# A change to a kernel

A Trainium2 kernel in raw Bass for eight cores. Each change is traced through the code before it is run; then its result is given, and at the end why.

## The inputs

From the reference program:

~~~python
D_MODEL = 1024
BATCH = 8
SEQ = 2048
DEPTH = 1
HEAD_DIM = 64
N_HEADS_A = 8
N_KV_A = 2
N_HEADS_B = 8
N_KV_B = 2
WIDTH_A = N_HEADS_A * HEAD_DIM
WIDTH_B = N_HEADS_B * HEAD_DIM
MIX_WIDTH = WIDTH_A + WIDTH_B
KV_A = N_KV_A * HEAD_DIM
KV_B = N_KV_B * HEAD_DIM
SPLIT_SIZES = (WIDTH_A, KV_A, KV_A, WIDTH_A, WIDTH_B, KV_B, KV_B, WIDTH_B)
IN_COLS = sum(SPLIT_SIZES)
Q_BLOCK = 128
WINDOW = 128
GRID_W = 64
ROPE_THETA = 10000.0
N_BUCKETS = 32
MAX_DISTANCE = 128
EPS = 1e-6
MASK_VALUE = -1e30
def setup_inputs(seed: int = 0) -> dict:
    key = jax.random.key(seed)
    ks = jax.random.split(key, 14)
    f32 = jnp.float32
    x = jax.random.normal(ks[0], (BATCH, SEQ, D_MODEL), f32)
    c = jax.random.normal(ks[1], (BATCH, D_MODEL), f32)
    w_ada = jax.random.normal(ks[2], (DEPTH, D_MODEL, 3 * D_MODEL), f32) * (0.3 * D_MODEL ** -0.5)
    b_ada = jax.random.normal(ks[3], (DEPTH, 3 * D_MODEL), f32) * 0.01
    g_pre = 1.0 + 0.05 * jax.random.normal(ks[4], (DEPTH, D_MODEL), f32)
    g_post = 1.0 + 0.05 * jax.random.normal(ks[5], (DEPTH, D_MODEL), f32)
    w_in = jax.random.normal(ks[6], (DEPTH, D_MODEL, IN_COLS), f32) * D_MODEL ** -0.5
    qn_a = 1.0 + 0.05 * jax.random.normal(ks[7], (DEPTH, HEAD_DIM), f32)
    kn_a = 1.0 + 0.05 * jax.random.normal(ks[8], (DEPTH, HEAD_DIM), f32)
    sink_b = jax.random.normal(ks[9], (DEPTH, N_HEADS_B), f32)
    w_out = jax.random.normal(ks[10], (DEPTH, MIX_WIDTH, D_MODEL), f32) * MIX_WIDTH ** -0.5
    rel_table = jax.random.normal(ks[11], (N_BUCKETS, N_HEADS_B), f32) * 0.5
    return {"x": x, "c": c, "w_ada": w_ada, "b_ada": b_ada, "g_pre": g_pre,
            "g_post": g_post, "w_in": w_in, "qn_a": qn_a, "kn_a": kn_a,
            "sink_b": sink_b, "w_out": w_out, "rel_table": rel_table}
~~~

## The kernel

This version passes the check below. Parts that the changes do not touch are left out, as marked.

~~~python
import contextlib
import numpy as np
import concourse.bass as bass
import concourse.mybir as mybir
from concourse.bass_utils import run_bass_kernel_spmd
F32 = mybir.dt.float32
BF16 = mybir.dt.bfloat16
AF = mybir.ActivationFunctionType
ALU = mybir.AluOpType
AX = mybir.AxisListType
S = 2048
D = 1024
NT = 16
KC = 8
EPS = 1e-6
N_CORES = 8
def _t5_bucket(rel):
    nb = 16
    max_exact = 8
    ret = (rel > 0).astype(np.int32) * nb
    n = np.abs(rel)
    nf = np.maximum(n, max_exact).astype(np.float32)
    large = max_exact + (np.log(nf / np.float32(max_exact)) / np.float32(np.log(128 / max_exact)) * np.float32(nb - max_exact)).astype(np.int32)
    large = np.minimum(large, nb - 1)
    return ret + np.where(n < max_exact, n, large)
def _constants():
# ... lines 27 to 34 left out
    rope = np.tile(np.concatenate([cos_a, cos_b, sin_a, sin_b], axis=1), (4, 1)).astype(np.float32)
# ... lines 36 to 46 left out
def build_program():
    nc = bass.Bass("TRN2", target_bir_lowering=False)
    def din(name, shape):
        return nc.dram_tensor(name, list(shape), F32, kind="ExternalInput").ap()
# ... lines 51 to 69 left out
    out_d = nc.dram_tensor("out", [S, D], F32, kind="ExternalOutput").ap()
    row_t = nc.dram_tensor("row", [8, 512], F32, kind="Internal")
    scr_t = nc.dram_tensor("scr", [8, 128, 512], F32, kind="Internal")
    scr_d = scr_t.ap()
    wada_v = wada_d.rearrange("c p (k n) -> c p k n", k=8)
    wcol_v = wcol_d.rearrange("c p (k n) -> c p k n", k=8)
    wout_v = wout_d.rearrange("(kc p) n -> p kc n", p=128)
    x_v = x_d.rearrange("(b p) d -> b p d", p=128)
    out_v = out_d.rearrange("(b p) d -> b p d", p=128)
    with contextlib.ExitStack() as stack:
        TOTAL_WORDS = 52880
        big = stack.enter_context(nc.sbuf_tensor("big", [128, TOTAL_WORDS], F32))
        psum = stack.enter_context(nc.psum_tensor("psum", [128, 8, 512], F32))
        def sem(name):
            return stack.enter_context(nc.semaphore(name))
        off = [0]
        def region(words):
            o = off[0]
            off[0] += words
            return o
# ... lines 90 to 103 left out
        def f32v(o, n, parts=slice(0, 128)):
            return big[parts, o:o + n]
        def bf16v(o, nwords, parts=slice(0, 128)):
            return big[parts, o:o + nwords].bitcast(BF16)
        hT = bf16v(o_hT, 8192).rearrange("p (k t) -> p k t", k=8)
        GT = bf16v(o_G, 8192).rearrange("p (k t) -> p k t", k=8)
        QKA = bf16v(o_QKA, 5120).rearrange("p (k t) -> p k t", k=5)
        QB = bf16v(o_QB, 4096).rearrange("p (k t) -> p k t", k=4)
        KB = bf16v(o_KB, 1024)
        V = bf16v(o_V, 2048).rearrange("p (b d) -> p b d", b=16)
        BT = f32v(o_BT, 3072).rearrange("p (h j) -> p h j", h=8)
        GG = f32v(o_GG, 1024)
        Wqkv = bf16v(o_W, 3584).rearrange("p (k n) -> p k n", k=8)
        wslot = [bf16v(o_W + i * 512, 512).rearrange("p (k n) -> p k n", k=8) for i in range(12)]
        woslot = [bf16v(o_W + i * 512, 512) for i in range(12)]
        wgate = bf16v(o_W + 7 * 512, 2048).rearrange("p (k n) -> p k n", k=8)
        grow = big[0:1, o_W + 2560:o_W + 3584]
        SLOT_KB, SLOT_QB, SLOT_GB = 7, (8, 9, 10, 11), (0, 1, 2, 3)
        SLOT_GA = (4, 5, 6, 4)
        SLOT_WO = (0, 1, 2, 3, 5, 6, 7, 8)
        sm = [o_SM]
        def small(words):
            o = sm[0]
            sm[0] += words
            return o
        cbf = bf16v(small(192), 192)
        ident_bf, sel_q, sel_k = cbf[:, 0:128], cbf[:, 128:256], cbf[:, 256:384]
        ones_bf = bf16v(small(32), 32)
# ... lines 132 to 144 left out
        ropec = f32v(small(192), 192)
        sinkb = f32v(small(8), 8)
        nsink = f32v(small(8), 8)
        nm = f32v(small(128), 128)
        den = f32v(small(128), 128)
        es = f32v(small(128), 128)
# ... lines 151 to 154 left out
        NXT = len(xt)
# ... lines 156 to 169 left out
        PT = [bf16v(o_A + i * 512, 512).rearrange("p (u q) -> p u q", u=2) for i in range(4)]
        Os = f32v(o_A + 2048, 512)
        Rs = f32v(o_A + 2560, 512)
        etmp = [f32v(o_A + 3072 + i * 512, 512) for i in range(2)]
        xg = [f32v(o_X + i * 512, 512) for i in range(2)]
        s4 = [f32v(o_B + i * 1536, 1536).rearrange("p (h j) -> p h j", h=4) for i in range(2)]
        P4 = [bf16v(o_B + 3072 + i * 768, 768).rearrange("p (h j) -> p h j", h=4) for i in range(2)]
        PTB = [bf16v(o_B + 4608 + i * 1536, 1536).rearrange("p (b q) -> p b q", b=24) for i in range(2)]
        ytile = [f32v(o_QKA + i * 1024, 1024) for i in range(3)]
        xr = [f32v(o_QB + i * 1024, 1024) for i in range(3)]
        junk5 = PT[0]
        def bank(b, parts=slice(0, 128)):
            return psum[parts, b, :]
        def bank_bf(b):
            return psum[:, b, :].bitcast(BF16)
        def t_bank(nt, f):
            return (0, 1, 4, 5)[f] if nt == 0 else f % 2
        lo, hi = slice(0, 64), slice(64, 128)
# ... lines 188 to 195 left out
        d_slot = [sem(f"d_slot{i}") for i in range(12)]
        d_wo = [sem(f"d_wo{i}") for i in range(8)]
        d_shuf = [sem(f"d_shuf{i}") for i in range(12)]
        d_ptb = [sem(f"d_ptb{i}") for i in range(2)]
        d_xr = [sem(f"d_xr{i}") for i in range(3)]
        d_out = [sem(f"d_out{i}") for i in range(3)]
        s_init, s_cexp, s_cact, s_mod, s_a1 = sem("s_init"), sem("s_cexp"), sem("s_cact"), sem("s_mod"), sem("s_a1")
# ... lines 203 to 207 left out
        s_qk, s_exp, s_pv, s_apc, s_ap = sem("s_qk"), sem("s_exp"), sem("s_pv"), sem("s_apc"), sem("s_ap")
        s_f, s_fev, s_tanh, s_gt = sem("s_f"), sem("s_fev"), sem("s_tanh"), sem("s_gt")
        s_g1, s_gr, s_g2, s_gg = sem("s_g1"), sem("s_gr"), sem("s_g2"), sem("s_gg")
        s_bqk, s_ttr, s_bts, s_bex, s_bes = sem("s_bqk"), sem("s_ttr"), sem("s_bts"), sem("s_bex"), sem("s_bes")
        s_bden, s_br, s_bn, s_bpv, s_bo = sem("s_bden"), sem("s_br"), sem("s_bn"), sem("s_bpv"), sem("s_bo")
        s_bp0 = sem("s_bp0")
        s_y, s_ysq, s_yln, s_yrstd, s_yt, s_yadd = sem("s_y"), sem("s_ysq"), sem("s_yln"), sem("s_yrstd"), sem("s_yt"), sem("s_yadd")
        def rope_banks(r):
            return (2, 3) if r % 2 == 0 else (4, 5)
        def n_rt(r):
            return 11 * (r // 3) + (0, 3, 7)[r % 3]
        pre_jobs = [("kb", 0, 0), ("qb", 0, 0), ("qb", 1, 0), ("qb", 2, 0), ("qb", 3, 0), ("kb", 0, 1), ("kb", 0, 2), ("kb", 0, 3)]
        NP = len(pre_jobs)
        itersA = [(hp, qc, kb) for hp in range(4) for qc in range(4) for kb in range(NT)]
        nA = len(itersA)
        def a_banks(i):
            return (0, 1) if i % 2 == 0 else (2, 3)
        OB1, OB2 = 4, 5
        nM = nA // 2
# ... lines 227 to 229 left out
        work = [[] for _ in range(nM)]
        feats = []
        def place(m, job):
            feats.append(job)
            work[m].append(job + (0,))
            work[m + 1].append(job + (1,))
        for G in range(16):
# ... lines 237 to 257 left out
        gate_number = {job: k for k, job in enumerate(gates)}
        in_bank6 = [w[0:3] for ws in work for w in ws if w[3] == 0] + [("bpv", NT - 1, 0)]
        order6 = {job: k for k, job in enumerate(in_bank6)}
        def keys(n):
            return (1 if n == 0 else 0), (2 if n == NT - 1 else 3)
        def sp_program(e):
# ... lines 264 to 283 left out
            for nt in range(4):
# ... lines 285 to 289 left out
                if nt == 1:
                    e.dma_start(out=scr_d, in_=bass.AP(row_t, 0, [[512, 8], [0, 128], [1, 512]])).then_inc(d_scr, 16)
                if nt == 2:
                    e.wait_ge(d_scr, 16)
                    e.dma_start(out=BT, in_=bass.AP(scr_t, 127, [[511, 128], [65536, 8], [1, 384]])).then_inc(d_bt, 16)
            e.dma_start(out=GG[0:1, :], in_=gpost_d).then_inc(d_gpost, 16)
            for n in range(NT):
                for hb in range(2):
                    e.wait_ge(s_bn, 2 * n + hb + 1)
                    if n == 0:
                        e.wait_ge(s_bp0, hb + 1)
                    if n >= 2:
                        e.wait_ge(s_bpv, n - 1)
                    e.dma_start_transpose(out=PTB[n % 2][:, 12 * hb:12 * hb + 12, :], in_=P4[hb].rearrange("p h j -> p (h j)")).then_inc(d_ptb[hb], 16)
                if n == 10:
                    e.wait_ge(s_fev, number[("ga", 2, 3)] + 1)
                    e.dma_start(out=grow, in_=bgate_d).then_inc(d_bgate, 16)
            for tb in range(3):
# ... lines 308 to 312 left out
                    e.dma_start(out=xr[tb % 3], in_=x_v[tb + 3]).then_inc(d_xr[tb % 3], 16)
            for i in range(3):
                e.wait_ge(d_out[i], 16 * len(range(i, NT, 3)))
        def sp_shuffle(e, r, nt):
            tsl = slice(nt * 512, (nt + 1) * 512)
            st = stage[r % 2]
            e.wait_ge(s_rst, r + 1)
            for q in range(4):
                if r % 3 == 0:
                    d0 = 64 * (q % 2) + 32 * (q // 2)
                    e.dma_start(out=QKA[d0:d0 + 32, 4, tsl], in_=st[32 * q:32 * q + 32, 0, :]).then_inc(d_shuf[r], 16)
                else:
                    for s in range(2):
                        d0 = 64 * (q // 2) + 32 * s
                        e.dma_start(out=QKA[d0:d0 + 32, 2 * (r % 3 - 1) + q % 2, tsl], in_=st[32 * q:32 * q + 32, s, :]).then_inc(d_shuf[r], 16)
        def pool_program(e):
# ... lines 329 to 347 left out
                e.dma_start(out=wslot[SLOT_GB[i]], in_=wcol_v[9 + i]).then_inc(d_slot[SLOT_GB[i]], 16)
                if i < 3:
                    e.dma_start(out=wslot[SLOT_GA[i]], in_=wcol_v[5 + i]).then_inc(d_slot[SLOT_GA[i]], 16)
            for n in range(NT):
                for hb in range(2):
                    pool_b_norm(e, n, hb)
                    if n >= 13 and n < 15:
                        for ch in (4 * (n - 13) + 2 * hb, 4 * (n - 13) + 2 * hb + 1):
                            if ch == 4:
                                e.wait_ge(s_g2, 2)
                            e.dma_start(out=woslot[SLOT_WO[ch]], in_=wout_v[:, ch, :]).then_inc(d_wo[ch], 16)
                if n == 4:
                    e.wait_ge(s_f, number[("ga", 0, 3)] + 1)
                    e.dma_start(out=wslot[SLOT_GA[3]], in_=wcol_v[8]).then_inc(d_slot[SLOT_GA[3]], 16)
                if n == 11:
                    e.wait_ge(s_f, number[("qb", 3, 3)] + 1)
                    e.dma_start(out=wgate, in_=wada_v[4]).then_inc(d_wgate, 16)
                if n == 12:
                    e.wait_ge(s_f, number[("gb", 3, 3)] + 1)
                    e.wait_ge(s_g1, 1)
                    e.dma_start(out=wgate, in_=wada_v[5]).then_inc(d_wgate, 16)
        def pool_rope(e, r):
            a, b = t1[r % 2], t2[r % 2]
            e.wait_ge(s_rt, n_rt(r + 1))
            if r >= 1 and r % 3 < 2:
                e.wait_ge(s_radd, 2 * r)
            if r % 3 == 0:
                e.tensor_tensor(out=a[lo, 0, :], in0=a[lo, 0, :], in1=b[lo, 0, :], op=ALU.subtract).then_inc(s_radd, 1)
                e.wait_ge(s_radd, 2 * r + 1)
                e.tensor_tensor(out=a[hi, 0, :], in0=a[hi, 0, :], in1=b[hi, 0, :], op=ALU.add).then_inc(s_radd, 1)
            else:
                e.tensor_tensor(out=a[:, 0, :], in0=a[:, 0, :], in1=b[:, 0, :], op=ALU.subtract).then_inc(s_radd, 1)
                e.tensor_tensor(out=a[:, 1, :], in0=a[:, 1, :], in1=b[:, 1, :], op=ALU.add).then_inc(s_radd, 1)
        def pool_b_norm(e, n, hb):
            c0, c1 = keys(n)
            jsl = slice(128 * c0, 128 * c1)
            i0 = 8 * n + 4 * hb
            e.wait_ge(s_br, 2 * n + hb + 1)
            if n == 0:
                e.memset(P4[hb][:, :, 0:128], 0.0).then_inc(s_bp0, 1)
            if n >= 1:
                e.wait_ge(d_ptb[hb], 16 * n)
            e.tensor_tensor(out=P4[hb][:, :, jsl], in0=s4[hb][:, :, jsl], in1=den[:, i0:i0 + 4].unsqueeze(2).broadcast_to([128, 4, 128 * (c1 - c0)]),
                            op=ALU.mult).then_inc(s_bn, 1)
        def pe_program(e):
            e.wait_ge(d_rel, 16)
            e.wait_ge(d_oh, 16)
            e.matmul(bank(6, slice(0, 8)), rel33, oh, start=True, stop=True).then_inc(s_brow, 1)
            e.wait_ge(d_cbf, 16)
            pe_transpose(e, 0, (0, 1, 2, 3))
# ... lines 398 to 431 left out
            for m in range(nM):
                if m + 1 < nM:
                    pe_a_qk(e, 2 * m + 2)
                    pe_a_qk(e, 2 * m + 3)
                pe_b_qk(e, m // 8, m % 8)
                pe_a_pv(e, 2 * m)
                pe_a_pv(e, 2 * m + 1)
                for k, a, b, part in work[m]:
                    if k == "bpv":
                        pe_b_pv(e, a)
# ... lines 442 to 453 left out
        def pe_transpose(e, nt, fills):
            for f in fills:
                tps = bank_bf(t_bank(nt, f)).rearrange("p (k t) -> p k t", k=2)
                if nt >= 1:
                    e.wait_ge(s_hT, 2 * (4 * nt + f - 1))
                for i in range(4):
                    e.wait_ge(s_xn, 4 * nt + i + 1)
                    for k in range(2):
                        kc = 2 * f + k
                        mm = e.transpose(tps[:, k, i * 128:(i + 1) * 128], xn[i][:, kc * 128:(kc + 1) * 128], ident_bf)
                mm.then_inc(s_T, 1)
# ... lines 465 to 485 left out
        def pe_rope_sum(e, r):
            e.wait_ge(s_rsq, r + 1)
            if r >= 1:
                e.wait_ge(s_rln, r)
            if r % 3 == 0:
                e.matmul(bank(6), sel_k, sq[r % 2][:, 0, :], start=True, stop=True).then_inc(s_rss, 1)
            else:
                e.matmul(bank(6), sel_q, sq[r % 2][:, 0, :], start=True, stop=False)
                e.matmul(bank(6), sel_q, sq[r % 2][:, 1, :], start=False, stop=True).then_inc(s_rss, 1)
        def pe_v(e, i):
            if i == 0:
                e.wait_ge(d_wv, 16)
                e.wait_ge(s_a1, 1)
            if i >= 1:
                e.wait_ge(s_vev, i)
            for half in range(2):
                tb = 2 * i + half
                for kc in range(KC):
                    mm = e.matmul(bank(7)[:, half * 256:(half + 1) * 256], hT[:, kc, tb * 128:(tb + 1) * 128], Wqkv[:, kc, 640:896],
                                  start=(kc == 0), stop=(kc == KC - 1))
            mm.then_inc(s_v, 1)
        def pe_pre(e, i):
            k, j, nt = pre_jobs[i]
            slot = SLOT_KB if k == "kb" else SLOT_QB[j]
            if nt == 0:
                e.wait_ge(d_slot[slot], 16)
            if i < 2:
                e.wait_ge(s_hT, 32)
            if i >= 2:
                e.wait_ge(s_pfe, i - 1)
            for kc in range(KC):
                mm = e.matmul(bank(i % 2), wslot[slot][:, kc, :], hT[:, kc, nt * 512:(nt + 1) * 512], start=(kc == 0), stop=(kc == KC - 1))
            mm.then_inc(s_pf, 1)
        def pe_a_qk(e, i):
            hp, qc, kb = itersA[i]
            sL, sU = a_banks(i)
            if hp == 0 and qc == 0 and kb % 4 == 0:
                e.wait_ge(d_shuf[3 * (kb // 4)], 64)
            if hp % 2 == 0 and kb == 0:
                e.wait_ge(d_shuf[3 * qc + 1 + hp // 2], 128)
            if i == 0:
                e.wait_ge(s_pfe, NP)
            if i == 1:
                e.wait_ge(s_rt, n_rt(11))
                e.wait_ge(s_rsq, 11)
            if i >= 2:
                e.wait_ge(s_exp, i - 1)
            qsl, ksl = slice(qc * 512, (qc + 1) * 512), slice(kb * 128, (kb + 1) * 128)
            e.matmul(bank(sL), QKA[lo, 4, ksl], QKA[lo, hp, qsl], start=True, stop=True)
            e.matmul(bank(sU), QKA[hi, 4, ksl], QKA[hi, hp, qsl], start=True, stop=True).then_inc(s_qk, 1)
        def pe_a_pv(e, i):
            hp, qc, kb = itersA[i]
            g = i // NT
            pt = PT[i % 4]
            st, sp_ = (kb == 0), (kb == NT - 1)
            if i == 0:
                e.wait_ge(s_rt, n_rt(12))
                e.wait_ge(s_vev, 8)
            if kb == 0 and g >= 1:
                e.wait_ge(s_apc, 2 * g)
            e.wait_ge(s_exp, i + 1)
            e.matmul(bank(OB1, lo), V[:, kb, 0:64], pt[:, 0, :], start=st, stop=sp_)
            e.matmul(bank(OB1, hi), V[:, kb, 64:128], pt[:, 1, :], start=st, stop=sp_)
            e.matmul(bank(OB2, lo), ones_bf, pt[:, 0, :], start=st, stop=sp_)
            e.matmul(bank(OB2, hi), ones_bf, pt[:, 1, :], start=st, stop=sp_).then_inc(s_pv, 1)
        def pe_wait_bank6(e, job):
            k = order6[job]
            if k == 0:
                e.wait_ge(s_rln, 12)
                return
            kind, a, b = in_bank6[k - 1]
            if kind == "bpv":
                e.wait_ge(s_bo, a + 1)
            elif kind == "g1":
                e.wait_ge(s_gr, 2 * a + 1)
            elif kind == "g2":
                e.wait_ge(s_gg, a + 1)
            else:
                e.wait_ge(s_fev, number[(kind, a, b)] + 1)
# ... lines 565 to 581 left out
        def pe_gate(e, n):
            e.wait_ge(d_wgate, 16 * (n + 1))
            pe_wait_bank6(e, ("g1", n, 0))
            for kc in range(KC):
                mm = e.matmul(bank(6, slice(0, 1)), cact_bf[:, kc:kc + 1], wgate[:, kc, :], start=(kc == 0), stop=(kc == KC - 1))
            mm.then_inc(s_g1, 1)
        def pe_gate_bcast(e, n):
            pe_wait_bank6(e, ("g2", n, 0))
            e.wait_ge(s_gr, 2 * n + 2)
            e.matmul(bank(6), ones_f[0:1, :], grow[:, n * 512:(n + 1) * 512], start=True, stop=True).then_inc(s_g2, 1)
        def pe_b_qk(e, n, h):
            j, parts = 2 * (h // 4) + h % 2, (lo, hi)[(h // 2) % 2]
            c0, c1 = keys(n)
            ksl = slice(128 * (n - 1 + c0), 128 * (n - 1 + c1))
            qsl = slice(128 * n, 128 * (n + 1))
            if n == 0 and h == 0:
                e.wait_ge(s_pfe, NP)
                e.wait_ge(s_vev, 8)
            else:
                e.wait_ge(s_ttr, 8 * n + h)
            if h == 0 and n % 4 == 0 and n >= 4:
                e.wait_ge(s_fev, number[("qb", 3, n // 4)] + 1)
            e.matmul(bank(7)[:, 0:128 * (c1 - c0)], QB[parts, j, qsl], KB[parts, ksl], start=True, stop=True).then_inc(s_bqk, 1)
        def pe_b_pv(e, n):
            c0, c1 = keys(n)
            pt = PTB[n % 2].rearrange("p (g u j c) q -> p g u j c q", g=2, u=2, j=2)
            pe_wait_bank6(e, ("bpv", n, 0))
            for hb in range(2):
                e.wait_ge(d_ptb[hb], 16 * (n + 1))
            for c in range(c0, c1):
                for u, parts in ((0, lo), (1, hi)):
                    mm = e.matmul(bank(6, parts), V[:, n - 1 + c, 128 + 64 * u:192 + 64 * u], pt[:, :, u, :, c, :], start=(c == c0), stop=(c == c1 - 1))
            mm.then_inc(s_bpv, 1)
        def pe_out(e, tb):
            b0 = 0 if tb % 2 == 0 else 2
            if tb % 4 == 0:
                e.wait_ge(s_ap, 6 * (13 + tb // 4))
            e.wait_ge(s_bo, tb + 1)
            if tb < 2:
                e.wait_ge(s_exp, nA - 1 + tb)
            if tb >= 2:
                e.wait_ge(s_yt, tb - 1)
            for n in range(2):
                for ch in range(8):
                    mm = e.matmul(bank(b0 + n), GT[:, ch, tb * 128:(tb + 1) * 128], woslot[SLOT_WO[ch]][:, n * 512:(n + 1) * 512],
                                  start=(ch == 0), stop=(ch == 7))
            mm.then_inc(s_y, 1)
        def act_program(e):
# ... lines 630 to 657 left out
                act_rope_rq(e, r + 2)
            for i in range(len(pre_jobs)):
                act_pre(e, i)
            for m in range(nM + 1):
                if m < nM:
                    act_a_exp(e, 2 * m)
                    act_a_exp(e, 2 * m + 1)
                if m >= 1:
                    act_b_exp(e, (m - 1) // 8, (m - 1) % 8)
                    for k, a, b, part in work[m - 1]:
                        if k in ("ga", "gb") and part == 1:
                            act_tanh(e, k, a, b)
            for tb in range(NT):
                b0 = 0 if tb % 2 == 0 else 2
                yps = psum[:, b0:b0 + 2, :]
                e.wait_ge(s_y, tb + 1)
                e.activation(out=junk5, in_=yps, func=AF.Square, accum_out=ss5[:, tb:tb + 1]).then_inc(s_ysq, 1)
                e.wait_ge(s_ysq, tb + 1)
                e.activation(out=rstd5[:, tb:tb + 1], in_=ss5[:, tb:tb + 1], func=AF.Ln, scale=1.0 / D, bias=4 * EPS).then_inc(s_yln, 1)
                e.wait_ge(s_yln, tb + 1)
                e.activation(out=rstd5[:, tb:tb + 1], in_=rstd5[:, tb:tb + 1], func=AF.Exp, scale=-0.5).then_inc(s_yrstd, 1)
# ... lines 679 to 691 left out
        def act_rope_sq(e, r):
            ba, bb = rope_banks(r)
            e.wait_ge(s_rmm, r + 1)
            if r >= 2:
                e.wait_ge(s_rss, r - 1)
            if r % 3 == 0:
                e.activation(out=sq[r % 2][:, 0, :], in_=bank(ba), func=AF.Square).then_inc(s_rsq, 1)
            else:
                e.activation(out=sq[r % 2], in_=psum[:, ba:ba + 2, :], func=AF.Square).then_inc(s_rsq, 1)
        def act_rope_rq(e, r):
            e.wait_ge(s_rss, r + 1)
            if r >= 2:
                e.wait_ge(s_rst, r - 1)
            e.activation(out=rq[r % 2], in_=bank(6), func=AF.Ln, scale=1.0 / 64, bias=EPS).then_inc(s_rln, 1)
            e.wait_ge(s_rln, r + 1)
            e.activation(out=rq[r % 2], in_=rq[r % 2], func=AF.Exp, scale=-0.5).then_inc(s_rrq, 1)
        def act_v(e, i):
            e.wait_ge(s_v, i + 1)
            e.activation(out=V[:, 2 * i:2 * i + 2, :], in_=bank(7).rearrange("p (b d) -> p b d", b=2), func=AF.Copy).then_inc(s_vev, 1)
        def act_pre(e, i):
            k, j, nt = pre_jobs[i]
            tsl = slice(nt * 512, (nt + 1) * 512)
            e.wait_ge(s_pf, i + 1)
            if i == 0:
                e.wait_ge(s_xn, NT)
            e.activation(out=KB[:, tsl] if k == "kb" else QB[:, j, tsl], in_=bank(i % 2), func=AF.Copy).then_inc(s_pfe, 1)
        def act_a_exp(e, i):
            sL, sU = a_banks(i)
            e.wait_ge(s_qk, i + 1)
            if i == 0:
                e.wait_ge(s_rt, n_rt(12))
            if i >= 4:
                e.wait_ge(s_pv, i - 3)
            e.activation(out=PT[i % 4], in_=psum[:, sL:sL + 2, :], func=AF.Exp, scale=0.125).then_inc(s_exp, 1)
        def act_tanh(e, k, j, nt):
            g = gate_number[(k, j, nt)]
            e.wait_ge(s_fev, number[(k, j, nt)] + 1)
            if g >= 2:
                e.wait_ge(s_gt, g - 1)
            e.activation(out=etmp[g % 2], in_=xg[g % 2], func=AF.Tanh, scale=0.5).then_inc(s_tanh, 1)
        def act_b_exp(e, n, h):
            c0, c1 = keys(n)
            jsl = slice(128 * c0, 128 * c1)
            t = s4[h // 4][:, h % 4, jsl]
            e.wait_ge(s_ttr, 8 * n + h + 1)
            e.activation(out=t, in_=t, func=AF.Exp, scale=-1.0, bias=nm[:, 8 * n + h:8 * n + h + 1], accum_out=den[:, 8 * n + h:8 * n + h + 1]).then_inc(s_bex, 1)
            if h % 4 == 3:
                i0 = 8 * n + h - 3
                e.wait_ge(s_bts, 2 * n + h // 4 + 1)
                e.activation(out=es[:, i0:i0 + 4], in_=es[:, i0:i0 + 4], func=AF.Exp).then_inc(s_bes, 1)
        def dve_program(e):
            e.memset(ones_bf, 1.0).then_inc(s_init, 1)
            e.memset(ones_f, 1.0).then_inc(s_init, 1)
            e.memset(ss1, 0.0).then_inc(s_init, 1)
            e.memset(ss5, 0.0).then_inc(s_init, 1)
            e.memset(den, 0.0).then_inc(s_init, 1)
            e.memset(nm, 0.0).then_inc(s_init, 1)
            e.wait_ge(s_cexp, 1)
            e.tensor_scalar(out=e_sb, in0=e_sb, scalar1=1.0, scalar2=1.0, op0=ALU.add, op1=ALU.mult).then_inc(s_cact, 1)
# ... lines 751 to 800 left out
            for m in range(nM + 5):
                G, k8 = m // 8, m % 8
                if m < nM:
                    dve_b_scores(e, G, k8)
                if m < nM and k8 == 7:
                    dve_a_copy(e, G)
                for k, a, b, part in (work[m] if m < nM else ()):
                    if k == "bpv":
# ... lines 809 to 812 left out
                        dve_gate_copy(e, a)
                    elif part == 1:
                        dve_feat(e, k, a, b)
                if G >= 1 and k8 < 4:
                    dve_a_recip(e, G - 1, k8)
                if G >= 1 and k8 == 4:
                    dve_a_post(e, G - 1)
                for k, a, b, part in (work[m - 2] if 2 <= m < nM + 2 else ()):
                    if k in ("ga", "gb") and part == 1:
                        dve_gt(e, k, a, b)
                if m >= 2 and m - 2 < nM and (m - 2) % 4 == 3:
                    dve_b_den(e, (m - 2) // 8, ((m - 2) % 8) // 4)
            for tb in range(NT):
                b0 = 0 if tb % 2 == 0 else 2
                yi = tb % 3
# ... lines 828 to 830 left out
                e.scalar_tensor_tensor(out=ytile[yi].rearrange("p (u q) -> p u q", u=2), in0=psum[:, b0:b0 + 2, :], scalar=rstd5[:, tb:tb + 1],
                                       in1=GG.rearrange("p (u q) -> p u q", u=2), op0=ALU.mult, op1=ALU.mult).then_inc(s_yt, 1)
                e.wait_ge(s_yt, tb + 1)
                e.wait_ge(d_xr[yi], 16 * (tb // 3 + 1))
# ... lines 835 to 837 left out
        def dve_xn(e, nt):
            e.wait_ge(s_rstd, nt + 1)
            if nt >= 1:
                e.wait_ge(s_T, 4 * nt)
            for i in range(4):
                tb = 4 * nt + i
                e.tensor_scalar_mul(out=xn[i], in0=xt[tb % NXT], scalar1=rstd1[:, tb:tb + 1]).then_inc(s_xn, 1)
        def dve_hT(e, nt, fills):
            for f in fills:
                src = bank_bf(t_bank(nt, f)).rearrange("p (k t) -> p k t", k=2)
                e.wait_ge(s_T, 4 * nt + f + 1)
                for k in range(2):
                    kc = 2 * f + k
                    e.tensor_scalar(out=hT[:, kc, nt * 512:(nt + 1) * 512], in0=src[:, k, :], scalar1=a1[:, kc:kc + 1], scalar2=modT[:, kc:kc + 1],
                                    op0=ALU.mult, op1=ALU.add).then_inc(s_hT, 1)
# ... lines 853 to 872 left out
        def dve_rope_out(e, r):
            e.wait_ge(s_radd, 2 * r + 2)
            e.wait_ge(s_rrq, r + 1)
            if r >= 2:
                e.wait_ge(d_shuf[r - 2], 64 if (r - 2) % 3 == 0 else 128)
            if r % 3 == 0:
                e.tensor_tensor(out=stage[r % 2][:, 0, :], in0=t1[r % 2][:, 0, :], in1=rq[r % 2], op=ALU.mult).then_inc(s_rst, 1)
            else:
                e.tensor_tensor(out=stage[r % 2], in0=t1[r % 2], in1=rq[r % 2].unsqueeze(1).broadcast_to([128, 2, 512]), op=ALU.mult).then_inc(s_rst, 1)
        def dve_a_copy(e, g):
            e.wait_ge(s_pv, NT * (g + 1))
            if g >= 1:
                e.wait_ge(s_ap, 6 * g)
            e.tensor_copy(out=Rs, in_=bank(OB2)).then_inc(s_apc, 1)
            e.tensor_copy(out=Os, in_=bank(OB1)).then_inc(s_apc, 1)
        def dve_a_recip(e, g, k):
            qsl = slice(128 * k, 128 * k + 128)
            if k == 0:
                e.wait_ge(s_apc, 2 * g + 2)
            e.reciprocal(out=Rs[:, qsl], in_=Rs[:, qsl]).then_inc(s_ap, 1)
        def dve_a_post(e, g):
            hp, qc = g // 4, g % 4
            qsl = slice(qc * 512, (qc + 1) * 512)
            e.wait_ge(s_ap, 6 * g + 4)
            e.wait_ge(s_gt, gate_number[("ga", hp, qc)] + 1)
            e.tensor_tensor(out=Rs, in0=Rs, in1=GT[:, hp, qsl], op=ALU.mult).then_inc(s_ap, 1)
            e.wait_ge(s_ap, 6 * g + 5)
            e.tensor_tensor(out=GT[:, hp, qsl], in0=Os, in1=Rs, op=ALU.mult).then_inc(s_ap, 1)
        def dve_feat(e, k, j, nt):
            tsl = slice(nt * 512, (nt + 1) * 512)
            e.wait_ge(s_f, number[(k, j, nt)] + 1)
            if k == "qb":
                e.tensor_copy(out=QB[:, j, tsl], in_=bank(6)).then_inc(s_fev, 1)
            else:
                g = gate_number[(k, j, nt)]
                if g >= 2:
                    e.wait_ge(s_gt, g - 1)
                e.tensor_copy(out=xg[g % 2], in_=bank(6)).then_inc(s_fev, 1)
        def dve_gt(e, k, j, nt):
            g = gate_number[(k, j, nt)]
            e.wait_ge(s_tanh, g + 1)
            e.scalar_tensor_tensor(out=GT[:, j if k == "ga" else 4 + j, nt * 512:(nt + 1) * 512], in0=etmp[g % 2], scalar=1.0, in1=xg[g % 2],
                                   op0=ALU.add, op1=ALU.mult).then_inc(s_gt, 1)
        def dve_gate_row(e, n):
            nsl = slice(n * 512, (n + 1) * 512)
            e.wait_ge(d_bgate, 16)
            e.wait_ge(d_gpost, 16)
            e.wait_ge(s_g1, n + 1)
            e.tensor_tensor(out=grow[:, nsl], in0=bank(6, slice(0, 1)), in1=grow[:, nsl], op=ALU.add).then_inc(s_gr, 1)
            e.wait_ge(s_gr, 2 * n + 1)
            e.tensor_tensor(out=grow[:, nsl], in0=grow[:, nsl], in1=GG[0:1, nsl], op=ALU.mult).then_inc(s_gr, 1)
        def dve_gate_copy(e, n):
            e.wait_ge(s_g2, n + 1)
            e.tensor_copy(out=GG[:, n * 512:(n + 1) * 512], in_=bank(6)).then_inc(s_gg, 1)
        def dve_b_scores(e, n, h):
            hb = h // 4
            c0, c1 = keys(n)
            jsl = slice(128 * c0, 128 * c1)
            e.wait_ge(s_bqk, 8 * n + h + 1)
            if n >= 1 and h % 4 == 0:
                e.wait_ge(s_bn, 2 * (n - 1) + hb + 1)
            e.tensor_tensor_reduce(out=s4[hb][:, h % 4, jsl], in0=bank(7)[:, 0:128 * (c1 - c0)], in1=BT[:, h, jsl], scale=-0.125,
                                   scalar=nsink[:, h:h + 1], op0=ALU.add, op1=ALU.min, accum_out=nm[:, 8 * n + h:8 * n + h + 1]).then_inc(s_ttr, 1)
            if h % 4 == 3:
                i0 = 8 * n + h - 3
                e.wait_ge(s_ttr, 8 * n + h + 1)
                e.tensor_tensor(out=es[:, i0:i0 + 4], in0=nm[:, i0:i0 + 4], in1=sinkb[:, h - 3:h + 1], op=ALU.add).then_inc(s_bts, 1)
        def dve_b_den(e, n, hb):
            i0 = 8 * n + 4 * hb
            k = 2 * n + hb
            e.wait_ge(s_bex, 4 * k + 4)
            e.wait_ge(s_bes, k + 1)
            e.tensor_tensor(out=den[:, i0:i0 + 4], in0=den[:, i0:i0 + 4], in1=es[:, i0:i0 + 4], op=ALU.add).then_inc(s_bden, 1)
            e.wait_ge(s_bden, k + 1)
            e.reciprocal(out=den[:, i0:i0 + 4], in_=den[:, i0:i0 + 4]).then_inc(s_br, 1)
        def dve_b_out(e, n):
            nsl = slice(128 * n, 128 * (n + 1))
            e.wait_ge(s_bpv, n + 1)
            if n % 4 == 0:
                e.wait_ge(s_gt, gate_number[("gb", 3, n // 4)] + 1)
            e.tensor_tensor(out=GT[:, 4:8, nsl], in0=bank(6).rearrange("p (j q) -> p j q", j=4), in1=GT[:, 4:8, nsl],
                            op=ALU.mult).then_inc(s_bo, 1)
        with nc.Block() as block:
            @block.sync
            def _(e):
                sp_program(e)
            @block.gpsimd
            def _(e):
                pool_program(e)
            @block.tensor
            def _(e):
                pe_program(e)
            @block.scalar
            def _(e):
                act_program(e)
            @block.vector
            def _(e):
                dve_program(e)
    mybir.codegen_inst_isa_subclasses(nc)
    return nc
def _host_inputs(x, c, w_ada, b_ada, g_pre, g_post, w_in, qn_a, kn_a, sink_b, w_out, rel_table):
# ... lines 974 to 988 left out
    qa, ka, va, ga = w_in[:, 0:512], w_in[:, 512:640], w_in[:, 640:768], w_in[:, 768:1280]
    qb, kb, vb, gb = w_in[:, 1280:1792], w_in[:, 1792:1920], w_in[:, 1920:2048], w_in[:, 2048:2560]
# ... lines 991 to 997 left out
    def by_partition(w):
        return np.ascontiguousarray(w.reshape(8, 128, -1).transpose(1, 0, 2).reshape(128, -1))
# ... lines 1000 to 1007 left out
    gains[:, 0] = np.tile(qn[first], 4)
    gains[:, 1] = np.tile(qn[second], 4)
# ... lines 1010 to 1035 left out
_NC_CACHE = {}
def kernel(x, c, w_ada, b_ada, g_pre, g_post, w_in, qn_a, kn_a, sink_b, w_out, rel_table):
    in_maps = _host_inputs(x, c, w_ada, b_ada, g_pre, g_post, w_in, qn_a, kn_a, sink_b, w_out, rel_table)
    if "nc" not in _NC_CACHE:
        _NC_CACHE["nc"] = build_program()
    nc = _NC_CACHE["nc"]
    res = run_bass_kernel_spmd(nc, in_maps, core_ids=list(range(N_CORES)))
    out = np.stack([np.asarray(r["out"], np.float32) for r in res.results], axis=0)
    return out
~~~

## The check

Each version is built for the chip and then run in the instruction-level simulator with its race detector on. The run must end, and the outputs must be finite and agree with the reference within bounds. A version can fail by a data race, a semaphore race, a deadlock, NaN or inf, wrong values, a read of memory that it has not written, or a refusal by the build. The simulator fills memory that was never written with NaN and refuses most reads of bytes that still belong to an earlier tile.

## Change 1, to the kernel above

~~~diff
--- before.py
+++ after.py
@@ -71,6 +71,8 @@
     row_t = nc.dram_tensor("row", [8, 512], F32, kind="Internal")
     scr_t = nc.dram_tensor("scr", [8, 128, 512], F32, kind="Internal")
     scr_d = scr_t.ap()
+    sum_t = nc.dram_tensor("sums", [4, 512], F32, kind="Internal")
+    rec_t = nc.dram_tensor("recs", [2, 512], F32, kind="Internal")
     wada_v = wada_d.rearrange("c p (k n) -> c p k n", k=8)
     wcol_v = wcol_d.rearrange("c p (k n) -> c p k n", k=8)
     wout_v = wout_d.rearrange("(kc p) n -> p kc n", p=128)
@@ -170,6 +172,8 @@
         PT = [bf16v(o_A + i * 512, 512).rearrange("p (u q) -> p u q", u=2) for i in range(4)]
         Os = f32v(o_A + 2048, 512)
         Rs = f32v(o_A + 2560, 512)
+        sums = ropec[0:32, 0:64]
+        recs = ropec[0:32, 64:96]
         etmp = [f32v(o_A + 3072 + i * 512, 512) for i in range(2)]
         xg = [f32v(o_X + i * 512, 512) for i in range(2)]
         s4 = [f32v(o_B + i * 1536, 1536).rearrange("p (h j) -> p h j", h=4) for i in range(2)]
@@ -196,6 +200,7 @@
         d_slot = [sem(f"d_slot{i}") for i in range(12)]
         d_wo = [sem(f"d_wo{i}") for i in range(8)]
         d_shuf = [sem(f"d_shuf{i}") for i in range(12)]
+        d_s1, d_s2, d_r1, d_r2 = sem("d_s1"), sem("d_s2"), sem("d_r1"), sem("d_r2")
         d_ptb = [sem(f"d_ptb{i}") for i in range(2)]
         d_xr = [sem(f"d_xr{i}") for i in range(3)]
         d_out = [sem(f"d_out{i}") for i in range(3)]
@@ -210,7 +215,7 @@
         s_g1, s_gr, s_g2, s_gg = sem("s_g1"), sem("s_gr"), sem("s_g2"), sem("s_gg")
         s_bqk, s_ttr, s_bts, s_bex, s_bes = sem("s_bqk"), sem("s_ttr"), sem("s_bts"), sem("s_bex"), sem("s_bes")
         s_bden, s_br, s_bn, s_bpv, s_bo = sem("s_bden"), sem("s_br"), sem("s_bn"), sem("s_bpv"), sem("s_bo")
-        s_bp0 = sem("s_bp0")
+        s_bp0, s_bsh, s_pp = sem("s_bp0"), sem("s_bsh"), sem("s_pp")
         s_y, s_ysq, s_yln, s_yrstd, s_yt, s_yadd = sem("s_y"), sem("s_ysq"), sem("s_yln"), sem("s_yrstd"), sem("s_yt"), sem("s_yadd")
         def rope_banks(r):
             return (2, 3) if r % 2 == 0 else (4, 5)
@@ -295,7 +300,9 @@
             e.dma_start(out=GG[0:1, :], in_=gpost_d).then_inc(d_gpost, 16)
             for n in range(NT):
                 for hb in range(2):
-                    e.wait_ge(s_bn, 2 * n + hb + 1)
+                    if hb == 1:
+                        sp_sums(e, n)
+                    e.wait_ge(s_bn, 4 * (2 * n + hb) + 4)
                     if n == 0:
                         e.wait_ge(s_bp0, hb + 1)
                     if n >= 2:
@@ -313,6 +320,15 @@
                     e.dma_start(out=xr[tb % 3], in_=x_v[tb + 3]).then_inc(d_xr[tb % 3], 16)
             for i in range(3):
                 e.wait_ge(d_out[i], 16 * len(range(i, NT, 3)))
+        def sp_sums(e, g):
+            e.wait_ge(s_apc, 2 * g + 1)
+            e.dma_start(out=sum_t.ap(), in_=Rs[0:97:32, :]).then_inc(d_s1, 16)
+            e.wait_ge(d_s1, 16 * (g + 1))
+            e.dma_start(out=sums.rearrange("p (r j) -> p r j", r=4), in_=sum_t.ap().rearrange("r (p j) -> p r j", j=16)).then_inc(d_s2, 16)
+            e.wait_ge(s_ap, 2 * g + 2)
+            e.dma_start(out=rec_t.ap().rearrange("u (p j) -> p u j", j=16), in_=recs.rearrange("p (u j) -> p u j", u=2)).then_inc(d_r1, 16)
+            e.wait_ge(d_r1, 16 * (g + 1))
+            e.dma_start(out=Rs, in_=bass.AP(rec_t, 0, [[512, 2], [0, 64], [1, 512]])).then_inc(d_r2, 16)
         def sp_shuffle(e, r, nt):
             tsl = slice(nt * 512, (nt + 1) * 512)
             st = stage[r % 2]
@@ -348,9 +364,17 @@
                 e.dma_start(out=wslot[SLOT_GB[i]], in_=wcol_v[9 + i]).then_inc(d_slot[SLOT_GB[i]], 16)
                 if i < 3:
                     e.dma_start(out=wslot[SLOT_GA[i]], in_=wcol_v[5 + i]).then_inc(d_slot[SLOT_GA[i]], 16)
-            for n in range(NT):
-                for hb in range(2):
-                    pool_b_norm(e, n, hb)
+            for m in range(nM + 3):
+                if m < nM:
+                    pool_b_shift(e, m // 8, m % 8)
+                if m >= 8 and m % 8 == 5:
+                    pool_a_post(e, m // 8 - 1)
+                if m < 6 or m % 4 != 2:
+                    continue
+                n, hb = (m - 6) // 8, (m - 6) // 4 % 2
+                pool_b_norm(e, n, hb)
+                if hb == 0:
+                    continue
                     if n >= 13 and n < 15:
                         for ch in (4 * (n - 13) + 2 * hb, 4 * (n - 13) + 2 * hb + 1):
                             if ch == 4:
@@ -366,6 +390,7 @@
                     e.wait_ge(s_f, number[("gb", 3, 3)] + 1)
                     e.wait_ge(s_g1, 1)
                     e.dma_start(out=wgate, in_=wada_v[5]).then_inc(d_wgate, 16)
+            pool_a_post(e, 15)
         def pool_rope(e, r):
             a, b = t1[r % 2], t2[r % 2]
             e.wait_ge(s_rt, n_rt(r + 1))
@@ -387,8 +412,23 @@
                 e.memset(P4[hb][:, :, 0:128], 0.0).then_inc(s_bp0, 1)
             if n >= 1:
                 e.wait_ge(d_ptb[hb], 16 * n)
-            e.tensor_tensor(out=P4[hb][:, :, jsl], in0=s4[hb][:, :, jsl], in1=den[:, i0:i0 + 4].unsqueeze(2).broadcast_to([128, 4, 128 * (c1 - c0)]),
-                            op=ALU.mult).then_inc(s_bn, 1)
+            for h in range(4):
+                e.tensor_scalar(out=P4[hb][:, h, jsl], in0=s4[hb][:, h, jsl], scalar1=den[:, i0 + h:i0 + h + 1], scalar2=1.0,
+                                op0=ALU.mult, op1=ALU.mult).then_inc(s_bn, 1)
+        def pool_b_shift(e, n, h):
+            c0, c1 = keys(n)
+            t = s4[h // 4][:, h % 4, 128 * c0:128 * c1]
+            e.wait_ge(s_ttr, 8 * n + h + 1)
+            e.tensor_scalar(out=t, in0=t, scalar1=-1.0, scalar2=nm[:, 8 * n + h:8 * n + h + 1], op0=ALU.mult, op1=ALU.add).then_inc(s_bsh, 1)
+        def pool_a_post(e, g):
+            hp, qc = g // 4, g % 4
+            qsl = slice(qc * 512, (qc + 1) * 512)
+            e.wait_ge(d_r2, 16 * (g + 1))
+            e.wait_ge(s_apc, 2 * g + 2)
+            e.wait_ge(s_gt, gate_number[("ga", hp, qc)] + 1)
+            e.tensor_tensor(out=Rs, in0=Rs, in1=GT[:, hp, qsl], op=ALU.mult).then_inc(s_pp, 1)
+            e.wait_ge(s_pp, 2 * g + 1)
+            e.tensor_tensor(out=GT[:, hp, qsl], in0=Os, in1=Rs, op=ALU.mult).then_inc(s_pp, 1)
         def pe_program(e):
             e.wait_ge(d_rel, 16)
             e.wait_ge(d_oh, 16)
@@ -434,8 +474,7 @@
                     pe_a_qk(e, 2 * m + 2)
                     pe_a_qk(e, 2 * m + 3)
                 pe_b_qk(e, m // 8, m % 8)
-                pe_a_pv(e, 2 * m)
-                pe_a_pv(e, 2 * m + 1)
+                pe_a_pv(e, m)
                 for k, a, b, part in work[m]:
                     if k == "bpv":
                         pe_b_pv(e, a)
@@ -533,21 +572,22 @@
             qsl, ksl = slice(qc * 512, (qc + 1) * 512), slice(kb * 128, (kb + 1) * 128)
             e.matmul(bank(sL), QKA[lo, 4, ksl], QKA[lo, hp, qsl], start=True, stop=True)
             e.matmul(bank(sU), QKA[hi, 4, ksl], QKA[hi, hp, qsl], start=True, stop=True).then_inc(s_qk, 1)
-        def pe_a_pv(e, i):
-            hp, qc, kb = itersA[i]
-            g = i // NT
-            pt = PT[i % 4]
-            st, sp_ = (kb == 0), (kb == NT - 1)
-            if i == 0:
+        def pe_a_pv(e, m):
+            g = 2 * m // NT
+            if m == 0:
                 e.wait_ge(s_rt, n_rt(12))
                 e.wait_ge(s_vev, 8)
-            if kb == 0 and g >= 1:
+            if m % 8 == 0 and g >= 1:
                 e.wait_ge(s_apc, 2 * g)
-            e.wait_ge(s_exp, i + 1)
-            e.matmul(bank(OB1, lo), V[:, kb, 0:64], pt[:, 0, :], start=st, stop=sp_)
-            e.matmul(bank(OB1, hi), V[:, kb, 64:128], pt[:, 1, :], start=st, stop=sp_)
-            e.matmul(bank(OB2, lo), ones_bf, pt[:, 0, :], start=st, stop=sp_)
-            e.matmul(bank(OB2, hi), ones_bf, pt[:, 1, :], start=st, stop=sp_).then_inc(s_pv, 1)
+            for i in (2 * m, 2 * m + 1):
+                kb = i % NT
+                e.wait_ge(s_exp, i + 1)
+                for u, parts in ((0, lo), (1, hi)):
+                    e.matmul(bank(OB1, parts), V[:, kb, 64 * u:64 * u + 64], PT[i % 4][:, u, :], start=(kb == 0), stop=(kb == NT - 1))
+            for k in range(4):
+                mm = e.matmul(bank(OB2, slice(32 * k, 32 * k + 32)), ones_bf[:, 0:32], PT[(2 * m + k % 2) % 4][:, k // 2, :],
+                              start=(m % 8 == 0), stop=(m % 8 == 7))
+            mm.then_inc(s_pv, 1)
         def pe_wait_bank6(e, job):
             k = order6[job]
             if k == 0:
@@ -615,7 +655,7 @@
         def pe_out(e, tb):
             b0 = 0 if tb % 2 == 0 else 2
             if tb % 4 == 0:
-                e.wait_ge(s_ap, 6 * (13 + tb // 4))
+                e.wait_ge(s_pp, 2 * (13 + tb // 4))
             e.wait_ge(s_bo, tb + 1)
             if tb < 2:
                 e.wait_ge(s_exp, nA - 1 + tb)
@@ -658,15 +698,15 @@
                 act_rope_rq(e, r + 2)
             for i in range(len(pre_jobs)):
                 act_pre(e, i)
-            for m in range(nM + 1):
+            for m in range(nM + 3):
                 if m < nM:
                     act_a_exp(e, 2 * m)
                     act_a_exp(e, 2 * m + 1)
-                if m >= 1:
-                    act_b_exp(e, (m - 1) // 8, (m - 1) % 8)
-                    for k, a, b, part in work[m - 1]:
-                        if k in ("ga", "gb") and part == 1:
-                            act_tanh(e, k, a, b)
+                if m >= 6 and m % 4 == 2:
+                    act_b_exp(e, (m - 6) // 8, (m - 6) // 4 % 2)
+                for k, a, b, part in (work[m - 2] if m >= 2 and m - 2 < nM else ()):
+                    if k in ("ga", "gb") and part == 1:
+                        act_tanh(e, k, a, b)
             for tb in range(NT):
                 b0 = 0 if tb % 2 == 0 else 2
                 yps = psum[:, b0:b0 + 2, :]
@@ -721,7 +761,7 @@
             if i == 0:
                 e.wait_ge(s_rt, n_rt(12))
             if i >= 4:
-                e.wait_ge(s_pv, i - 3)
+                e.wait_ge(s_pv, (i - 4) // 2 + 1)
             e.activation(out=PT[i % 4], in_=psum[:, sL:sL + 2, :], func=AF.Exp, scale=0.125).then_inc(s_exp, 1)
         def act_tanh(e, k, j, nt):
             g = gate_number[(k, j, nt)]
@@ -729,16 +769,15 @@
             if g >= 2:
                 e.wait_ge(s_gt, g - 1)
             e.activation(out=etmp[g % 2], in_=xg[g % 2], func=AF.Tanh, scale=0.5).then_inc(s_tanh, 1)
-        def act_b_exp(e, n, h):
+        def act_b_exp(e, n, hb):
             c0, c1 = keys(n)
-            jsl = slice(128 * c0, 128 * c1)
-            t = s4[h // 4][:, h % 4, jsl]
-            e.wait_ge(s_ttr, 8 * n + h + 1)
-            e.activation(out=t, in_=t, func=AF.Exp, scale=-1.0, bias=nm[:, 8 * n + h:8 * n + h + 1], accum_out=den[:, 8 * n + h:8 * n + h + 1]).then_inc(s_bex, 1)
-            if h % 4 == 3:
-                i0 = 8 * n + h - 3
-                e.wait_ge(s_bts, 2 * n + h // 4 + 1)
-                e.activation(out=es[:, i0:i0 + 4], in_=es[:, i0:i0 + 4], func=AF.Exp).then_inc(s_bes, 1)
+            k = 2 * n + hb
+            t = s4[hb][:, :, 128 * c0:128 * c1]
+            i0 = 8 * n + 4 * hb
+            e.wait_ge(s_bts, k + 1)
+            e.activation(out=es[:, i0:i0 + 4], in_=es[:, i0:i0 + 4], func=AF.Exp).then_inc(s_bes, 1)
+            e.wait_ge(s_bsh, 4 * k + 4)
+            e.activation(out=t, in_=t, func=AF.Exp).then_inc(s_bex, 1)
         def dve_program(e):
             e.memset(ones_bf, 1.0).then_inc(s_init, 1)
             e.memset(ones_f, 1.0).then_inc(s_init, 1)
@@ -802,6 +841,10 @@
                 G, k8 = m // 8, m % 8
                 if m < nM:
                     dve_b_scores(e, G, k8)
+                if m >= 6 and m < nM + 3 and m % 4 == 2:
+                    dve_b_den(e, (m - 6) // 8, (m - 6) // 4 % 2)
+                if G >= 1 and k8 == 2:
+                    dve_a_recip(e, G - 1)
                 if m < nM and k8 == 7:
                     dve_a_copy(e, G)
                 for k, a, b, part in (work[m] if m < nM else ()):
@@ -813,15 +856,9 @@
                         dve_gate_copy(e, a)
                     elif part == 1:
                         dve_feat(e, k, a, b)
-                if G >= 1 and k8 < 4:
-                    dve_a_recip(e, G - 1, k8)
-                if G >= 1 and k8 == 4:
-                    dve_a_post(e, G - 1)
-                for k, a, b, part in (work[m - 2] if 2 <= m < nM + 2 else ()):
+                for k, a, b, part in (work[m - 3] if 3 <= m < nM + 3 else ()):
                     if k in ("ga", "gb") and part == 1:
                         dve_gt(e, k, a, b)
-                if m >= 2 and m - 2 < nM and (m - 2) % 4 == 3:
-                    dve_b_den(e, (m - 2) // 8, ((m - 2) % 8) // 4)
             for tb in range(NT):
                 b0 = 0 if tb % 2 == 0 else 2
                 yi = tb % 3
@@ -880,24 +917,20 @@
             else:
                 e.tensor_tensor(out=stage[r % 2], in0=t1[r % 2], in1=rq[r % 2].unsqueeze(1).broadcast_to([128, 2, 512]), op=ALU.mult).then_inc(s_rst, 1)
         def dve_a_copy(e, g):
-            e.wait_ge(s_pv, NT * (g + 1))
+            e.wait_ge(s_pv, 8 * (g + 1))
             if g >= 1:
-                e.wait_ge(s_ap, 6 * g)
+                e.wait_ge(s_pp, 2 * g)
             e.tensor_copy(out=Rs, in_=bank(OB2)).then_inc(s_apc, 1)
             e.tensor_copy(out=Os, in_=bank(OB1)).then_inc(s_apc, 1)
-        def dve_a_recip(e, g, k):
-            qsl = slice(128 * k, 128 * k + 128)
-            if k == 0:
-                e.wait_ge(s_apc, 2 * g + 2)
-            e.reciprocal(out=Rs[:, qsl], in_=Rs[:, qsl]).then_inc(s_ap, 1)
-        def dve_a_post(e, g):
-            hp, qc = g // 4, g % 4
-            qsl = slice(qc * 512, (qc + 1) * 512)
-            e.wait_ge(s_ap, 6 * g + 4)
-            e.wait_ge(s_gt, gate_number[("ga", hp, qc)] + 1)
-            e.tensor_tensor(out=Rs, in0=Rs, in1=GT[:, hp, qsl], op=ALU.mult).then_inc(s_ap, 1)
-            e.wait_ge(s_ap, 6 * g + 5)
-            e.tensor_tensor(out=GT[:, hp, qsl], in0=Os, in1=Rs, op=ALU.mult).then_inc(s_ap, 1)
+        def dve_a_recip(e, g):
+            part = sums.rearrange("p (u s j) -> p u s j", u=2, s=2)
+            rec = recs.rearrange("p (u j) -> p u j", u=2)
+            e.wait_ge(d_s2, 16 * (g + 1))
+            if g >= 1:
+                e.wait_ge(d_r1, 16 * g)
+            e.tensor_tensor(out=rec, in0=part[:, :, 0, :], in1=part[:, :, 1, :], op=ALU.add).then_inc(s_ap, 1)
+            e.wait_ge(s_ap, 2 * g + 1)
+            e.reciprocal(out=recs, in_=recs).then_inc(s_ap, 1)
         def dve_feat(e, k, j, nt):
             tsl = slice(nt * 512, (nt + 1) * 512)
             e.wait_ge(s_f, number[(k, j, nt)] + 1)
@@ -930,7 +963,7 @@
             jsl = slice(128 * c0, 128 * c1)
             e.wait_ge(s_bqk, 8 * n + h + 1)
             if n >= 1 and h % 4 == 0:
-                e.wait_ge(s_bn, 2 * (n - 1) + hb + 1)
+                e.wait_ge(s_bn, 4 * (2 * (n - 1) + hb) + 4)
             e.tensor_tensor_reduce(out=s4[hb][:, h % 4, jsl], in0=bank(7)[:, 0:128 * (c1 - c0)], in1=BT[:, h, jsl], scale=-0.125,
                                    scalar=nsink[:, h:h + 1], op0=ALU.add, op1=ALU.min, accum_out=nm[:, 8 * n + h:8 * n + h + 1]).then_inc(s_ttr, 1)
             if h % 4 == 3:
@@ -938,12 +971,15 @@
                 e.wait_ge(s_ttr, 8 * n + h + 1)
                 e.tensor_tensor(out=es[:, i0:i0 + 4], in0=nm[:, i0:i0 + 4], in1=sinkb[:, h - 3:h + 1], op=ALU.add).then_inc(s_bts, 1)
         def dve_b_den(e, n, hb):
+            c0, c1 = keys(n)
             i0 = 8 * n + 4 * hb
             k = 2 * n + hb
-            e.wait_ge(s_bex, 4 * k + 4)
+            e.wait_ge(s_bex, k + 1)
+            e.tensor_reduce(out=den[:, i0:i0 + 4], in_=s4[hb][:, :, 128 * c0:128 * c1], axis=AX.X, op=ALU.add).then_inc(s_bden, 1)
+            e.wait_ge(s_bden, 2 * k + 1)
             e.wait_ge(s_bes, k + 1)
             e.tensor_tensor(out=den[:, i0:i0 + 4], in0=den[:, i0:i0 + 4], in1=es[:, i0:i0 + 4], op=ALU.add).then_inc(s_bden, 1)
-            e.wait_ge(s_bden, k + 1)
+            e.wait_ge(s_bden, 2 * k + 2)
             e.reciprocal(out=den[:, i0:i0 + 4], in_=den[:, i0:i0 + 4]).then_inc(s_br, 1)
         def dve_b_out(e, n):
             nsl = slice(128 * n, 128 * (n + 1))
~~~

### Trace

1. The hunks, in the diff's order.
   - DRAM: new `sum_t` [4,512] and `rec_t` [2,512].
   - SBUF: `sums` is `ropec[0:32, 0:64]` and `recs` is `ropec[0:32, 64:96]`.
   - Semaphores: new `d_s1`, `d_s2`, `d_r1`, `d_r2`, `s_bsh`, `s_pp`.
   - SP: the transposes wait on `s_bn` in fours; `sp_sums(n)` runs before each hb=1 transpose.
   - Pool: the loop becomes `for m in range(nM + 3)` with shifts, A posts and norms, around DMA lines that stay as context. `pool_b_norm` makes four increments; `pool_b_shift` and `pool_a_post` are new.
   - PE: `pe_a_pv(e, m)` covers two key blocks; bank 5 sums go to four 32-row quadrants. `pe_out` waits on `s_pp`.
   - ACT: one B exp per half, at m = 8n+4hb+6; tanh uses `work[m - 2]`; the PT wait is recounted.
   - DVE: `dve_b_den` reduces and moves to the front of the trip; recip works on `recs`; gt uses `work[m - 3]`; the A post leaves.

2. PT and `s_pv`. `pe_a_pv(m)` reads `PT[(2m)%4]` and `PT[(2m+1)%4]` and adds 1. `act_a_exp(i)` waits for `(i - 4) // 2 + 1`: i=4 and i=5 wait for 1, which is pv(0); i=255 waits for 126, which is pv(125), the reader of i=251. `dve_a_copy(0)` waits for 8, which is pv(7), and g=15 waits for 128. Closed by these counts.

3. Quadrant sums. For k=0..3 the output partitions are 0, 32, 64, 96, the half is `k // 2` and the block parity is `k % 2`. Start is at m%8==0 and stop at m%8==7. The Trainium skill says on its PSUM page that accumulation groups in different quadrants of one bank are independent. Rows 0 and 1 of `sum_t` belong to u=0, rows 2 and 3 to u=1, and `part` is split as u=2, s=2, so the add pairs correctly.

4. The round trip of the sums. `Rs` is written by DVE, then read by the first DMA after `s_apc` 2g+1. `d_s1` is awaited before `sum_t` is read. DVE waits for `d_s2`, adds, waits for `s_ap` 2g+1, and inverts. SP waits for `s_ap` 2g+2, writes `rec_t`, waits for `d_r1`, then fills `Rs` with each row repeated over 64 partitions. Pool waits for `d_r2`. The full counts of 16 are what the skill's DMA page requires for ordering.
   Could the next g overwrite something early? Its first DMA needs `dve_a_copy(g+1)`, which needs `s_pp` 2(g+1), which needs `d_r2` of g. That closes `Rs`, `rec_t` and `sum_t`. The last reads of `ropec` before that are in left-out lines of `pool_program`; SP's first write follows an `s_apc` increment that comes late on DVE, after its waits on Pool's rope work.

5. The B path. ttr of head h adds to `s_ttr`; Pool's shift waits for 8n+h+1 and forms nm − s. ACT waits for `s_bsh` 4k+4: 4 for k=0, 128 for k=31. DVE waits for `s_bex` k+1, reduces, then adds `es` after `s_bden` 2k+1, then inverts after 2k+2. Norm waits for `s_br`, scales each head by its own den and adds 4 to `s_bn`. SP and the next ttr wait for 4(2n+hb)+4. The formula equals the removed exp(−s + nm), and `es` is still added to den.

6. Can the printed engines lock? For n=0: the last shift is at Pool m=7, ACT's second exp at m=10, DVE's den(0,1) and recip(0) at m=10, Pool's norm(0,1) at m=10 and A post(0) at m=13. SP's `sp_sums(0)` needs the copy at DVE m=7 and the recip at m=10; its hb=1 transpose needs norm(0,1). DVE's copy(1) at m=15 needs Pool m=13, whose shift needs only ttr of m=13. At the end, m=130 carries den(15,1), recip(15) and norm(15,1), inside the limits 131 and 133; post(15) follows the Pool loop. No cycle arises here. Placement of feature jobs is left out, so the later gt by one trip cannot be settled.

7. New operands. Pool's tensors are all SBUF. Tensor_scalar takes an immediate with a [128,1] nm or den slice. The reduction over `AX.X` turns [128,4,W] into [128,4]. No operand breaks a rule stated by the skill.

8. The Pool loop with its context lines put in place:
   `pool_b_norm(e, n, hb)`, then `if hb == 0:` and, deeper, `continue`, then at the same depth as `continue` the retained `if n >= 13 and n < 15:`.
   That retained block had belonged to the body of `for hb in range(2)`. Its indentation is four columns deeper than `if hb == 0:`, so it now belongs to that `if`, after `continue`.
   Question: does any trip reach it? At m=110, n=13 and hb=0: `continue` leaves first. At m=114, n=13 and hb=1: the `if` body is skipped entirely. At m=118 and m=122 (n=14) the same happens. No trip runs it.

9. What the block did: `e.dma_start(out=woslot[SLOT_WO[ch]], in_=wout_v[:, ch, :]).then_inc(d_wo[ch], 16)`. Before the change n=13 issued ch 0 to 3 and n=14 issued ch 4 to 7. Now none of the eight is emitted, and no other printed line loads `wout_v` or increments `d_wo`. The later `if n == 4`, `n == 11` and `n == 12` sit at the outer depth and still run for hb=1.

10. The consumer. `pe_out` reads `woslot[SLOT_WO[ch]]` for all eight chunks, and its printed waits are `s_pp`, `s_bo`, `s_exp` and `s_yt`, none of which follows a weight load. The passing version ran under a race detector with these DMAs on Pool's queue, so a wait on `d_wo` must stand before that matmul; the tail of `pe_program` is partly left out and is the natural place. With each `d_wo` left at 0, PE stops there. `s_y` then never rises, so ACT stops at `e.wait_ge(s_y, tb + 1)`, DVE stops behind it, and SP stops at `d_out`. Were there no wait, the slots would hold gate and query weights, and the result would be finite but wrong.

11. Remaining places. `pe_out`'s wait `2 * (13 + tb // 4)` is 26 for the first row block, the end of g=12 (hp=3, qc=0), and 32 for the last, the end of g=15. It closes.

12. Weighing. The attention changes keep their counts. The unreachable output-weight loads occur on every schedule, after the attention loop. The forecast is a hang at the output projection, with wrong values the lesser alternative.

Verdict before the run: it deadlocks (chance of passing: 3 in 100).

### Result

The version deadlocked.

~~~text
DeadlockException: Deadlock detected!
simulate(): machine quiescent with 5 timeline(s) still parked — deadlock:
  Core 0: PE is stuck at I-4799 (EventSemaphore, just after kernel.py:653): d_wo0 (Sem143) is 0 and must be >= 16. Nothing found on this core adds to it.
  Core 0: SP is stuck at I-408 (EventSemaphore, just before kernel.py:318): s_yadd (Sem233) is 0 and must be >= 1. DVE I-7552 (TensorTensor, kernel.py:872) would add 1, but comes 4 instructions after I-7548, where DVE is stuck; 15 more instructions would add to it.
  Core 0: ACT is stuck at I-6286 (EventSemaphore, just before kernel.py:714): s_y (Sem228) is 0 and must be >= 1. PE I-4825 (Matmult, kernel.py:666) would add 1, but comes 26 instructions after I-4799, where PE is stuck; 15 more instructions would add to it.
  Core 0: DVE is stuck at I-7548 (EventSemaphore, just before kernel.py:868): s_yrstd (Sem231) is 0 and must be >= 1. ACT I-6291 (Activation, kernel.py:718) would add 1, but comes 5 instructions after I-6286, where ACT is stuck; 15 more instructions would add to it.
  Core 0: PL is stuck at I-7657 (EventSemaphore, just after kernel.py:431): barrier_Pool_Activation_PE_DVE_SP_gather (Sem96) is 0 and must be >= 4. ACT I-7648 (Drain, just after kernel.py:718) would add 1, but comes 97 instructions after I-6286, where ACT is stuck; 3 more instructions would add to it.
~~~

## Trying a fix

Steps 8 to 10 found this fault: PE at I-4799 finds `d_wo0` at 0 instead of 16, and the tool finds nothing that adds to it. The repair must issue all eight loads, so the block belongs after `pool_b_norm`, before the `hb == 0` exit.

~~~diff
--- before.py
+++ after.py
@@ -374,11 +374,11 @@
                 n, hb = (m - 6) // 8, (m - 6) // 4 % 2
                 pool_b_norm(e, n, hb)
+                if n >= 13 and n < 15:
+                    for ch in (4 * (n - 13) + 2 * hb, 4 * (n - 13) + 2 * hb + 1):
+                        if ch == 4:
+                            e.wait_ge(s_g2, 2)
+                        e.dma_start(out=woslot[SLOT_WO[ch]], in_=wout_v[:, ch, :]).then_inc(d_wo[ch], 16)
                 if hb == 0:
                     continue
-                    if n >= 13 and n < 15:
-                        for ch in (4 * (n - 13) + 2 * hb, 4 * (n - 13) + 2 * hb + 1):
-                            if ch == 4:
-                                e.wait_ge(s_g2, 2)
-                            e.dma_start(out=woslot[SLOT_WO[ch]], in_=wout_v[:, ch, :]).then_inc(d_wo[ch], 16)
                 if n == 4:
                     e.wait_ge(s_f, number[("ga", 0, 3)] + 1)
~~~

Trips m=110, 114, 118 and 122 now load chunks 0 to 7, two each, so every `d_wo` reaches 16. The wait for `s_g2` 2 returns at m=118 and holds the shifts from m=119 on. ACT needs shift 119 at m=122, so the second broadcast must come by then; its placement is left out, but likely early enough. The output phase, unreached so far, could hide another fault. Both risks look small. Chance of passing: 88 in 100.

The patched version passed the check.

The run confirms that all eight loads are issued, that the `s_g2` wait at m=118 is met in time and that no further fault shows up to the end of the check; the patched version was not run on a chip. The patch cures the fault and keeps every part of the change. It gives up nothing the change added: the moved block and its wait are those of the starting kernel. The forecast's "likely early enough" was a guess at left-out placement, and the run bears it out.

## Why change 1 failed

The deciding rule comes from the code and the message: a wait whose only increments are never issued cannot pass. Before the change the load block stood in the body of `for hb in range(2)`, with no `continue` ahead of it, so both halves reached it. A chip would hang too: the instruction stream itself lacks the increments. The Trainium skill's page on hangs lists unsatisfiable semaphore waits among the usual causes.

The trace in hindsight. The forecast before the run was right, and by the real cause. Step 8 decided it, and step 9 named the lost loads. Step 10 rested on a left-out line: the wait on `d_wo` is not printed in the code and was inferred from the passing version's race detector. The message confirms it. Step 10 has two false details. The first is "SP stops at `d_out`": SP stops earlier, on `s_yadd`, in the left-out output loop. The second is the fallback, that without a wait the slots "would hold gate and query weights" and give a finite result. `wgate` covers slots 7 to 10, so by then slots 7 and 8 hold `wada_v[5]` and no query weights. Partition 0 of slots 5 and 6 holds the fp32 `grow`, whose halves read as bf16 need not be finite. Step 6 left the placement of the feature jobs open; the engines reached the output stage in the failing run, and the patched version passed with the gt loop on `work[m - 3]`, which settles it for the simulator.

To carry over. When nested loops are flattened into one with an early `continue`, read the unchanged context lines at their new depth, and list for each semaphore still waited on the trips that now issue its increments.
